# A change to a kernel

A Trainium2 kernel in raw Bass. Each change is traced through the code before it is run; then its result is given, and at the end why.

## The inputs

From the reference program:

~~~python
D_MODEL = 1024
BATCH = 1
SEQ = 512
DEPTH = 2
N_MIXERS = 2
N_HYENA = (DEPTH + 1) // 2
N_RWKV = DEPTH // 2
RMS_EPS = 1e-6
HY_ORDER = 2
HY_N_PROJ = HY_ORDER + 1
HY_SHORT_CONV = 3
HY_EMB = 33
HY_BANDS = (HY_EMB - 1) // 2
HY_FILTER_WIDTH = 64
HY_DECAY_TARGET = 1e-2
HY_FAST_DECAY_PCT = 0.3
HY_SLOW_DECAY_PCT = 1.5
RW_HEAD = 64
RW_HEADS = D_MODEL // RW_HEAD
RW_DECAY_LORA = 64
RW_ICLR_LORA = 64
RW_VRES_LORA = 32
RW_GATE_LORA = 128
RW_GN_EPS = RW_HEAD * 1e-5
RW_N_LERP = 6
D_FF = ((8 * D_MODEL // 3 + 255) // 256) * 256
FFN_CONV = 3
_first_inputs = first_inputs
_narrow_inputs = first_inputs
DEPTH_2 = 1
MLA_HEADS = 4
QK_NOPE_DIM = 64
QK_ROPE_DIM = 32
V_HEAD_DIM = 64
Q_RANK = D_MODEL // 4
KV_RANK = D_MODEL // 8
ROPE_BASE = 10000.0
Q_BLOCK = 128
SG_GROUPS = 4
SG_WIDTH = D_MODEL // 4
SG_CHUNK = 128
CONV_WIDTH = D_MODEL // 4
CONV_K = 3
POOL_WINDOWS = (2, 4, 8, 16)
POOL_WIDTH = D_MODEL // 4
POOL_GROUP = POOL_WIDTH // 4
N_BRANCH = 4
EPS = 1e-6
N_MOD = 6
def setup_inputs(seed=0):
    out = dict(first_inputs(seed))
    for name, value in second_inputs(seed + 1).items():
        if name != "x":
            out[name + "_2"] = value
    for name, value in third_inputs(seed + 2).items():
        if name != "x":
            out[name + "_3"] = value
    return out
def setup_inputs(seed=0):
    import zlib
    import numpy as np
    out = dict(_drawn_inputs(seed))
    spreads = {}
    factors = {'gate_b_2': 3.44,
     'b_dw_3': 5.614,
     'g_conv_ln_3': 3.853,
     'b_conv_ln_3': 3.636,
     'g_out_attn_3': 3.644,
     'g_out_conv_3': 3.742,
     'g_norm2_3': 2.696}
    for name, (base, spread) in spreads.items():
        noise = np.random.default_rng([zlib.crc32(name.encode()), seed]).standard_normal(out[name].shape)
        drawn = base * np.exp(spread * noise) if base else spread * noise
        out[name] = jnp.asarray(drawn.astype(out[name].dtype))
    for name, factor in factors.items():
        out[name] = (out[name] * factor).astype(out[name].dtype)
    return out
~~~

## The kernel

This version passes the check below. Parts that the changes do not touch are left out, as marked.

~~~python
from contextlib import ExitStack, nullcontext
import numpy as np
import concourse.bass as bass
from concourse import mybir
F32 = mybir.dt.float32
F32R = mybir.dt.float32r
I32 = mybir.dt.int32
ACT = mybir.ActivationFunctionType
ALU = mybir.AluOpType
AX = mybir.AxisListType
P = 128
S = 512
D = 1024
DT = D // P
F1 = 2816
F1T = F1 // P
F2T = 4 * D // P
RING = 4
PARTS = 2
SLAB = 1024
BANKS = 4
NT = 66
EPS = 1e-6
NEG = -1e30
HD = 64
CH = 64
NCH = S // CH
# ... lines 28 to 61 left out
STREAM = [
    ("hy_in", 24, 1, 24), ("hy_kdft", 0, 0, 2), ("hy_udft", 0, 0, 2), ("hy_idft", 8, 0, 2), ("hy_out", 8, 1, 8),
# ... lines 64 to 67 left out
    ("in2", 16, 1, 16), ("gate2a", 16, 1, 16), ("br2_2", 8, 0, 2), ("br2_3", 8, 0, 2), ("gate2b", 16, 1, 16),
    ("br2_0", 8, 0, 2), ("br2_1", 8, 0, 2), ("out2", 8, 1, 8),
    ("ff1a_2", F2T // 2, 1, F2T // 2), ("ff2a_2", 8, 2, 16), ("ff1b_2", F2T // 2, 1, F2T // 2), ("ff2b_2", 8, 2, 16),
    ("in3a", 7, 1, 7), ("in3b", 14, 1, 14), ("v3", 4, 0, 4), ("out3", 8, 1, 8),
    ("ff1a_3", F2T // 2, 1, F2T // 2), ("ff2a_3", 8, 2, 16), ("ff1b_3", F2T // 2, 1, F2T // 2), ("ff2b_3", 8, 2, 16),
]
SPLIT = [("hy_in",), ("hy_out", "up0", "down0"), ("rw_r", "rw_k", "rw_v"), ("rw_o", "up1", "down1", "in2", "gate2a"), ("gate2b",),
         ("ff1a_2", "ff2a_2", "ff1b_2", "ff2b_2", "in3a", "in3b"),
         ("ff1a_3", "ff2a_3", "ff1b_3", "ff2b_3")]
class Stage:
    def __init__(self, name, tiles, per_tile, slabs, slab0, tile0, shared0):
        self.name, self.tiles, self.per_tile, self.slabs = name, tiles, per_tile, slabs
        self.slab0, self.tile0, self.shared0 = slab0, tile0, shared0
        self.split0 = self.run_end = None
# ... lines 82 to 89 left out
for _run in SPLIT:
    for _name in _run:
        STAGE[_name].split0, STAGE[_name].run_end = _split, STAGE[_run[-1]].slab0 + STAGE[_run[-1]].slabs
# ... lines 93 to 117 left out
class Tile:
    def __init__(self, st, j, it, body):
        self.st, self.j, self.it, self.body = st, j, it, body
        self.idx = j if it is None else it * body + j
        self.bank = (st.tile0 + j) % BANKS
    def ready(self):
        v = self.st.slab0 + (self.j + 1) * self.st.per_tile
        return v if self.it is None else self.it * (self.body * self.st.per_tile) + v
    def bank_uses(self):
        v = (self.st.tile0 + self.j) // BANKS
        return v if self.it is None else self.it * (self.body // BANKS) + v
def loop_tiles(eng, st, steps=None, body=8):
    full = st.tiles // body if st.per_tile and st.tiles >= 2 * body else 0
    peel = st.tiles - full * body if full else 0
    for j in range(peel):
        yield Tile(st, j, None, body)
    if full:
        if steps:
            steps.restart()
        with eng.Fori(0, full) as it:
            for j in range(peel, peel + body):
                yield Tile(st, j, it, body)
            if steps:
                steps.restart()
    else:
        for j in range(st.tiles):
            yield Tile(st, j, None, body)
def build(nc, d, out):
    ctx = ExitStack()
    with ctx:
        sems = {}
        def sem(name):
            if name not in sems:
                sems[name] = ctx.enter_context(nc.semaphore(name))
            return sems[name]
        def sb(name, shape, dt=F32):
            return ctx.enter_context(nc.sbuf_tensor(name, shape, dt))
        with nc.sbuf_tensor("w_high", [P, PARTS, SLAB], F32R) as w_high, \
                nc.sbuf_tensor("w_low", [P, PARTS, SLAB], F32R) as w_low:
            pass
        scratch = sb("scratch", [P, 2 * PARTS, SLAB])
        def in_arena(*tensors):
            with ExitStack() as place:
                return [place.enter_context(nc.sbuf_tensor(n, [P, tiles, S], F32R)) for n, tiles in tensors]
        _, hyH_high = in_arena(("gap8", 40), ("hyena_high", DT))
        ffG_high, ffG_low, _, ffH = in_arena(("ffn1_high", F1T), ("ffn1_low", F1T), ("gap1", 4), ("ffn1_h", 2 * DT))
        _, f_high, f_low, fH = in_arena(("gap2", 16), ("ffn2_high", F2T // 2), ("ffn2_low", F2T // 2),
                                        ("ffn2_h", 2 * DT))
        _, mixB_high, mixA_low, mixB_low, _, mixA_high = in_arena(
            ("gap5", 24), ("mix_b_high", DT), ("mix_a_low", DT), ("mix_b_low", DT), ("gap6", DT), ("mix_a_high", DT))
        _, bH = in_arena(("gap3", 48), ("in2_h", 2 * DT))
        _, H3_high, _, H3_low = in_arena(("gap4", 21), ("in3_high", DT), ("gap7", 24), ("in3_low", DT))
        _, mask2, _, sel3, _, mask3 = in_arena(("gap9", 30), ("mask2", 1), ("gap10", 4), ("sel3", 3), ("gap11", 10), ("mask3", 1))
        EYE, CAUSAL, CHUNKED = slice(0, P), slice(P, 2 * P), slice(2 * P, 2 * P + 64)
        def round_masks_act(a, masks):
            a.go(nc.scalar.activation(masks[:, 0, EYE], ident, ACT.Copy))
            a(nc.scalar.activation(masks[:, 0, P:2 * P + 64], const("causal", 0, P + 64), ACT.Copy))
        arena = sb("arena", [P, NT, S])
        ring = sb("ring", [P, RING, SLAB])
        X = sb("X", [P, DT, S])
        with nc.sbuf_tensor("h_low", [P, DT, S], F32R) as h_low:
            pass
        H = sb("H", [P, DT, S])
        root = sb("root", [P, S])
        par = sb("par", [P, NPAR])
        cst = sb("cst", [P, NCST])
        gp = ctx.enter_context(nc.psum_tensor("gp", [P, BANKS, S], F32))
# ... lines 185 to 187 left out
        def const(name, lo=0, hi=None):
            w = dict(CONSTS)[name]
            return cst[:, COFF[name] + lo:COFF[name] + (w if hi is None else hi)]
        ident, ones, bones = const("ident"), const("ones"), const("bones")
        landed = [sem(f"landed{i}") for i in range(RING)]
        slab_done = sem("slab_done")
# ... lines 194 to 202 left out
        class Count:
            def __init__(self):
                self.x = self.h = self.sums = self.sq = self.folds = self.high = 0
        def slab_wait(pe, slab, it=None, per_it=0):
            v = 16 * (slab // RING + 1)
            pe.wait_ge(landed[slab % RING], v if it is None else it * (16 * per_it // RING) + v)
        def bank_wait(pe, t):
            if t.it is not None or t.st.tile0 + t.j >= BANKS:
                pe.wait_ge(drained[t.bank], t.bank_uses())
        def stream_pe(pe, name, rhs, ksizes=None, width=P, before=None, body=8):
            st = STAGE[name]
            kt = ksizes or [DT] * st.per_tile
            for t in loop_tiles(pe, st, None, body):
                if before:
                    before(t)
                bank_wait(pe, t)
                k = 0
                for s, n in enumerate(kt):
                    slab = st.slab0 + t.j * st.per_tile + s
                    slab_wait(pe, slab, t.it, t.body * st.per_tile)
                    for i in range(n):
                        last = nc.tensor.matmul(gp[0:width, t.bank, :], ring[:, slab % RING, i * P:i * P + width],
                                                rhs(k, t), start=(k == 0), stop=(k == sum(kt) - 1))
                        k += 1
                    last.then_inc(slab_done, 1)
        high_ready, low_ready = sem("high_ready"), sem("low_ready")
        def split_act(act, slab, st, it=None, per_it=0):
            v = 16 * (slab // RING + 1)
            act.wait_ge(landed[slab % RING], v if it is None else it * (16 * per_it // RING) + v)
            nc.scalar.activation(w_high[:, slab % PARTS, :], ring[:, slab % RING, :], ACT.Copy).then_inc(high_ready, 1)
        def split_first_act(act, name):
            st = STAGE[name]
            for s in range(PARTS):
                split_act(act, st.slab0 + s, st)
        def split_ahead_act(act, t):
            st, per = t.st, t.st.per_tile
            for s in range(per):
                slab = st.slab0 + t.j * per + s
                if t.it is None and slab + PARTS >= st.run_end:
                    continue
                act.wait_ge(slab_done, slab + 1 if t.it is None else t.it * (t.body * per) + (slab + 1))
                split_act(act, slab + PARTS, st, t.it, t.body * per)
        def split_stage_act(act, a, name, body=8):
            for t in loop_tiles(act, STAGE[name], a, body):
                split_ahead_act(act, t)
        def split_pool(pool, g, run, lo=0, hi=None):
            st = STAGE[run[0]]
            n = (sum(STAGE[name].slabs for name in run) if hi is None else hi) - lo
            slab0, split0, body = st.slab0 + lo, st.split0 + lo, 8
            def low(slab, count):
                pool.wait_ge(high_ready, count)
                nc.gpsimd.tensor_tensor(w_low[:, slab % PARTS, :], ring[:, slab % RING, :], w_high[:, slab % PARTS, :],
                                        ALU.subtract).then_inc(low_ready, 1)
            if n >= body:
                with pool.Fori(0, n // body) as it:
                    for j in range(body):
# ... lines 259 to 286 stand in the diff
            return lambda k: tensor[:, base + k, :]
        h_made, h_high = sem("dft_ready"), sem("spec_read")
        def high_act(act, a, high, shift=None, keep=False):
            for k in range(DT):
                n_act.h += 1
                act.wait_ge(h_made, n_act.h)
                bias = None if shift is None else pcol("b_ada3", shift * DT + k)
                if keep:
                    a(nc.scalar.activation(H[:, k, :], H[:, k, :], ACT.Identity, bias=bias))
                if bias is None or keep:
                    nc.scalar.activation(high(k), H[:, k, :], ACT.Copy).then_inc(h_high, 1)
                else:
                    nc.scalar.activation(high(k), H[:, k, :], ACT.Identity, bias=bias).then_inc(h_high, 1)
        def split_h_dve(dve, v, high, low, make, shift=None):
            def lower(k):
                dve.wait_ge(h_high, n_dve.high + k + 1)
                if shift is None:
                    nc.vector.tensor_tensor(low(k), H[:, k, :], high(k).bitcast(F32), ALU.subtract).then_inc(h_ready, 1)
                else:
                    nc.vector.scalar_tensor_tensor(out=low(k), in0=H[:, k, :], scalar=pcol("b_ada3", shift * DT + k),
                                                   in1=high(k).bitcast(F32), op0=ALU.add,
# ... lines 308 to 314 left out
            n_dve.high += DT
            n_dve.h += DT
        def split_norm_dve(dve, v, gain, parts, g0=0):
# ... lines 318 to 320 left out
            split_h_dve(dve, v, tiles_of(parts), tiles_of(parts, DT), lambda k: nc.vector.scalar_tensor_tensor(
                out=H[:, k, :], in0=X[:, k, :], scalar=pcol(gain, g0 + k), in1=root[:], op0=ALU.mult, op1=ALU.mult))
        def split_gain_act(k, gain, g0, high):
            nc.scalar.activation(high(k), X[:, k, :], ACT.Copy, scale=pcol(gain, g0 + k))
        def split_gain_dve(k, gain, g0, high, low):
            nc.vector.scalar_tensor_tensor(out=low(k), in0=X[:, k, :], scalar=pcol(gain, g0 + k),
                                           in1=high(k).bitcast(F32), op0=ALU.mult, op1=ALU.subtract).then_inc(h_ready, 1)
        def residual_gain_act(act, a, name, gain, g0, high, sq):
            base = n_act.x - DT
            def made(k):
                act.wait_ge(x_ready, base + k + 1)
                split_gain_act(k, gain, g0, high)
                nc.scalar.activation(sq(k), X[:, k, :], ACT.Square).then_inc(sq_ready, 1)
            n_act.x += DT
            for t in loop_tiles(act, STAGE[name], a):
                split_ahead_act(act, t)
# ... lines 337 to 339 left out
        def residual_gain_dve(dve, v, name, bias, gain, g0, high, low, sq):
            def made(k):
                dve.wait_ge(sq_ready, n_dve.sq + k + 1)
                split_gain_dve(k, gain, g0, high, low)
                if k:
                    fold_dve(v, sq, k)
            for t in loop_tiles(dve, STAGE[name], v):
                consume_wait(dve, t)
                x = X[:, t.j, :]
                v.go(nc.vector.tensor_tensor(x, gp[:, t.bank, :], x, ALU.add) if bias is None else
# ... lines 350 to 358 left out
        def inverse_root(act, a, scale, eps, bank=0, into=None):
# ... lines 360 to 379 left out
        def consume_wait(eng, t):
            st = t.st
            if st.per_tile:
                eng.wait_ge(slab_done, t.ready())
            elif t.j < st.tiles - 1:
                eng.wait_ge(shared_done, st.shared0 + t.j + 1)
            else:
                eng.wait_ge(slab_done, st.slab0 + st.slabs)
# ... lines 388 to 465 left out
        def h_before(pe):
            n_pe.h += DT
            need = n_pe.h
            def before(t):
                if t.j == 0:
                    pe.wait_ge(h_ready, need)
# ... lines 472 to 529 left out
        def kdft_wait(eng, n):
            if n % 2:
                eng.wait_ge(slab_done, STAGE["hy_kdft"].slab0 + n // 2 + 1)
            else:
                eng.wait_ge(dft_ready, n // 2 + 1)
        def udft_wait(eng, n):
            if n % 4 == 3:
                eng.wait_ge(slab_done, STAGE["hy_udft"].slab0 + n // 4 + 1)
            else:
                eng.wait_ge(dft_ready, 2 + n // 4 * 3 + n % 4 + 1)
        def hyena_pe(pe):
# ... lines 541 to 575 left out
            split_pe(pe, "hy_in", tiles_of(hyH_high), tiles_of(h_low), before=split_x, body=24, beside=beside)
# ... lines 577 to 580 left out
            for j in range(2):
                slot = (st.slab0 + j) % RING
                slab_wait(pe, st.slab0 + j)
                for c in range(2):
# ... lines 585 to 590 left out
                    for q, base in enumerate((hKS, hKS, hKD, hKD)):
                        for tk in range(2):
                            last = nc.tensor.matmul(ps[:, q, :], ring[:, slot, (2 * q + tk) * P:(2 * q + tk + 1) * P],
                                                    arena[:, base + 2 * (2 * (q % 2) + tk) + c, :],
                                                    start=(tk == 0), stop=(tk == 1))
                    last.then_inc(slab_done if c else dft_ready, 1)
            st = STAGE["hy_udft"]
            for j in range(4):
                slot = (st.slab0 + j // 2) % RING
                slab_wait(pe, st.slab0 + j // 2)
                for c in range(2):
# ... lines 602 to 607 left out
                    for q in range(2):
                        for tk in range(2):
                            lo = (j % 2) * 512 + (2 * q + tk) * P
                            last = nc.tensor.matmul(ps[:, b + q, :], ring[:, slot, lo:lo + P],
                                                    arena[:, hUT + 2 * (2 * q + tk) + c, :],
                                                    start=(tk == 0), stop=(tk == 1))
                    last.then_inc(slab_done if n % 4 == 3 else dft_ready, 1)
            st = STAGE["hy_idft"]
            for s in range(2):
                slab_wait(pe, st.slab0 + s)
            pe.wait_ge(spec_read, K_READ + 8)
            for t in loop_tiles(pe, st):
                bank_wait(pe, t)
                for s, base in enumerate((hYR, hYI)):
                    for f in range(4):
# ... lines 623 to 625 left out
                        last = nc.tensor.matmul(gp[:, t.bank, s * 256:(s + 1) * 256], y,
                                                ring[:, (st.slab0 + s) % RING, f * 256:(f + 1) * 256],
                                                start=(f == 0), stop=(f == 3))
                    if t.j == st.tiles - 1:
                        last.then_inc(slab_done, 1)
                shared_tile_done(t, last)
            split_pe(pe, "hy_out", tiles_of(hyH_high), tiles_of(h_low),
                     before=lambda k: pe.wait_ge(hy_ready, k + 1))
        def hyena_act(act, a):
            act.wait_ge(par_in, 16)
            first = STAGE["hy_in"]
            for s in range(PARTS):
                for k in range(4 * s, 4 * s + 4):
                    act.wait_ge(x_in[k // 2], 16)
                    nc.scalar.activation(hyH_high[:, k, :], X[:, k, :], ACT.Copy,
                                         scale=pcol("norm_mix", k)).then_inc(hy_copied, 1)
                split_act(act, first.slab0 + s, first)
            for k in range(DT):
                nc.scalar.activation(arena[:, hX1 + k, :], X[:, k, :], ACT.Square).then_inc(sq_ready, 1)
            n_act.x += DT
            for t in loop_tiles(act, STAGE["hy_in"], a, body=24):
                nxt = t.j + 1
                if t.j != 1:
                    split_ahead_act(act, t)
                if t.j == 0:
                    split_ahead_act(act, Tile(t.st, 1, None, t.body))
                    act.wait_ge(cst_in, 16)
                    root_act(act, a)
                if TAP0 <= nxt + 1 < TAP0 + 8:
                    n = nxt + 1 - TAP0
                    if n >= 2:
                        act.wait_ge(f_comb, n - 1)
                    nc.scalar.activation(arena[:, hDEC + n % 2, :], f_delta[:, n % 2 * S:(n % 2 + 1) * S], ACT.Exp,
                                         scale=const("ntime", n // 2, n // 2 + 1)).then_inc(f_dec, 1)
# ... lines 660 to 675 left out
            for n in range(4):
                j, c = n // 2, n % 2
                ps = (aux, gp)[c]
                kdft_wait(act, n)
                if n >= 1:
                    act.wait_ge(spec_read, n)
                for q in range(2):
                    nc.scalar.activation(arena[:, hX1 + 4 + q, :], ps[:, 2 * q, :], ACT.Copy).then_inc(hy_copied, 1)
            split_first_act(act, "hy_out")
            for t in loop_tiles(act, STAGE["hy_idft"]):
                act.wait_ge(hy_scaled, 24 + t.j + 1)
                nc.scalar.activation(hyH_high[:, t.j, :], arena[:, hU + t.j, :], ACT.Copy).then_inc(hy_copied, 1)
            residual_gain_act(act, a, "hy_out", "norm_ffn", 0, tiles_of(ffH), arena_tiles(0))
        def hyena_pool(pool, g):
            split_pool(pool, g, ("hy_in",), 0, PARTS)
            pool.dma_start(f_z, d["hy_z"]).then_inc(f_in, 16)
            pool.dma_start(f_w[0:HY_EMB, 0:HY_W], d["hy_f_w1"]).then_inc(f_in, 16)
            pool.dma_start(f_w[:, HY_W:3 * HY_W], d["hy_f_w23"]).then_inc(f_in, 16)
            pool.dma_start(f_w4, d["hy_f_w4"]).then_inc(f_in, 16)
            pool.dma_start(f_delta, d["hy_delta"]).then_inc(f_in, 16)
            split_pool(pool, g, ("hy_in",), PARTS)
            for j in range(4):
                for c in range(2):
                    n = 2 * j + c
                    t1, t2, t3, t4 = (arena[:, hX1 + 4 * (n % 2) + i, :] for i in range(4))
                    pool.wait_ge(y_terms, 2 * n + 1)
                    nc.gpsimd.tensor_tensor(arena[:, hYR + n, :], t1, t2, ALU.subtract).then_inc(yspec, 1)
                    pool.wait_ge(y_terms, 2 * n + 2)
                    nc.gpsimd.tensor_tensor(arena[:, hYI + n, :], t3, t4, ALU.add).then_inc(yspec, 1)
            split_pool(pool, g, ("hy_out", "up0", "down0"))
        def hyena_dve(dve, v):
            dve.wait_ge(par_in, 16)
            for k in range(DT):
                dve.wait_ge(hy_copied, k + 1)
                split_gain_dve(k, "norm_mix", 0, tiles_of(hyH_high), tiles_of(h_low))
# ... lines 711 to 738 left out
            for t in loop_tiles(dve, STAGE["hy_in"], v, body=24):
# ... lines 740 to 756 left out
            for n in range(4):
                j, c = n // 2, n % 2
                ps = (aux, gp)[c]
                for q, base in enumerate((hKR, hKI)):
# ... lines 761 to 763 left out
                    lo = arena[:, base + 2 * (j + 2) + c, :]
# ... lines 765 to 799 left out
            residual_gain_dve(dve, v, "hy_out", lambda i: pcol("hy_b_out", i), "norm_ffn", 0, tiles_of(ffH),
                              tiles_of(ffH, DT), arena_tiles(0))
# ... lines 802 to 805 left out
        def ffn1_pe(pe, layer):
# ... lines 807 to 810 left out
            split_pe(pe, f"down{layer}", tiles_of(ffG_high), tiles_of(ffG_low), ksizes=[8, 8, 6],
                     before=lambda k: pe.wait_ge(pair_done, layer * F1T + 2 + k + 1))
# ... lines 813 to 818 left out
        def ada_load(sp, i, it=None, per_it=0):
            if i >= 2:
                sp.wait_ge(ada_used, i - 1 if it is None else it * per_it + (i - 1))
            src = d["ada"][i] if it is None else d["ada"][per_it:][it * per_it + (i - per_it)]
            sp.dma_start(ADA_W[i % 2], src).then_inc(ada_in[i % 2], 16)
        def ada_dve(dve, v, j, it=None):
            n = 16 * (j // 2 + 1)
            dve.wait_ge(ada_in[j % 2], n if it is None else it * 64 + n)
# ... lines 827 to 986 left out
        def rwkv_pe(pe):
            folded_norm_pe(pe, arena_tiles(ffX2))
            n_pe.h += DT
            def mix_before(m):
                def before(t):
                    if t.j == 0:
                        pe.wait_ge(rw_xx, (m + 1) * DT)
# ... lines 994 to 996 left out
            for t in loop_tiles(pe, st):
                bank_wait(pe, t)
                slab_wait(pe, st.slab0 + t.j)
# ... lines 1000 to 1003 left out
                last.then_inc(slab_done, 1)
# ... lines 1005 to 1023 left out
            for m in (3, 4, 5):
                split_pe(pe, MIX_STAGE[m], *(tiles_of(x) for x in MIX_PARTS[m % 2]),
                         before=lambda k, m=m: pe.wait_ge(rw_xx, m * DT + k + 1), beside=key_norms if m == 5 else None)
# ... lines 1027 to 1029 left out
            for name in ("rw_a2", "rw_w2"):
                st = STAGE[name]
                slab_wait(pe, st.slab0)
                slot = st.slab0 % RING
                for t in loop_tiles(pe, st):
                    bank_wait(pe, t)
# ... lines 1036 to 1040 left out
                    if t.j == st.tiles - 1:
                        last.then_inc(slab_done, 1)
# ... lines 1043 to 1071 left out
            def opening(it):
# ... lines 1073 to 1235 left out
            slab_wait(pe, st.slab0)
            pe.wait_ge(rw_gn, DT)
            for t in loop_tiles(pe, st):
                if t.j < 4:
                    scales(4 + t.j)
                bank_wait(pe, t)
# ... lines 1242 to 1245 left out
                if t.j == st.tiles - 1:
                    last.then_inc(slab_done, 1)
                shared_tile_done(t, last)
            split_pe(pe, "rw_o", tiles_of(hyH_high), tiles_of(ffG_high), before=lambda k: pe.wait_ge(yg_ready, k + 1))
# ... lines 1250 to 1335 left out
        def rwkv_pool(pool, g):
            split_pool(pool, g, ("rw_r", "rw_k", "rw_v"))
            pool.wait_ge(slab_done, STAGE["rw_a2"].slab0 + 1)
# ... lines 1339 to 1377 left out
        def rwkv_dve(dve, v):
# ... lines 1379 to 1393 left out
            for m in range(1, len(MIX)):
                if m >= 2:
                    st = STAGE[MIX_STAGE[m - 2]]
                    dve.wait_ge(slab_done, st.slab0 + (m - 1 if m - 2 < 3 else st.slabs))
# ... lines 1398 to 1469 left out
            dve.wait_ge(slab_done, STAGE["rw_w2"].slab0 + 1)
# ... lines 1471 to 1552 left out
            def low(t):
# ... lines 1554 to 1573 left out
            before = []
# ... lines 1575 to 1705 left out
        def attention_pe(pe, A, beside=None):
            def score(i):
# ... lines 1708 to 1713 left out
                lo, m = u.mask
# ... lines 1715 to 1727 left out
            for i, u in enumerate(A.units):
# ... lines 1729 to 1744 left out
        def attention_act(act, A, beside=None):
# ... lines 1746 to 1751 left out
            def exp(i):
# ... lines 1753 to 1756 left out
                nc.scalar.activation(A.p(n)[:, 0:u.nk], gp[:, n % A.banks, 0:u.nk], ACT.Exp, bias=stat(n, 1),
                                     scale=A.scale if u.root is None else u.root,
# ... lines 1759 to 1766 left out
        def attention_dve(dve, v, A, beside=None):
            def maximum(i):
# ... lines 1769 to 1771 left out
                if u.root is None:
# ... lines 1773 to 1777 left out
            for i, u in enumerate(A.units):
# ... lines 1779 to 1786 left out
                    beside(i)
        relu_ready, f_ready, o_sum = sem("relu_ready"), sem("f_ready"), sem("o_sum")
        fT = 64
        F2H = F2T // 2
# ... lines 1791 to 1797 stand in the diff
        def ffn2_pool(pool, g, b):
            split_pool(pool, g, (f"ff1a_{b}", f"ff2a_{b}", f"ff1b_{b}", f"ff2b_{b}"))
        def ffn2_relu_act(act, a, b, i):
            base = F2T * (b - 2) + F2H * i
            for t in loop_tiles(act, STAGE[f"ff1{'ab'[i]}_{b}"], a):
                split_ahead_act(act, t)
# ... lines 1804 to 1807 left out
        def ffn2_square_dve(dve, v, b, i):
# ... lines 1809 to 1811 left out
            for t in loop_tiles(dve, STAGE[f"ff1{'ab'[i]}_{b}"], v):
# ... lines 1813 to 1828 left out
        RP = slice(NOPE, QKD)
# ... lines 1830 to 1838 left out
                          lambda b, h=h: VM[:, b, h * VH:(h + 1) * VH],
                          aux[(h % 2) * 64:(h % 2) * 64 + 64, 1 + h // 2, qb * P:(qb + 1) * P])
                     for h in range(MLA_H) for qb in range(4)]
        MLA = Attention(mla_units, lambda n: arena[:, 10 + n % 2, :], lambda n: arena[:, 12 + n % 2, :],
                        float(QKD) ** -0.5, 0, mask2[:, 0, EYE])
        bsq = arena_tiles(bOUT)
        def two_pool(pool, g):
            split_pool(pool, g, ("in2", "gate2a"), 0, PARTS)
            pool.wait_ge(slab_done, STAGE["in2"].slab0)
            for dst, name in ((sm[:, 0:2048], "sm2"), (SGB, "sg_b"), (RCNT, "rcnt")):
                pool.dma_start(dst, d[name]).then_inc(sm_in, 16)
            pool.dma_start(POS.bitcast(I32), d["pos"].partition_broadcast(P)).then_inc(sm_in, 16)
            split_pool(pool, g, ("in2", "gate2a"), PARTS)
            split_pool(pool, g, ("gate2b",))
            ffn2_pool(pool, g, 2)
        def two_pe(pe):
            def beside(j):
                if j == 1:
                    final_sums_pe(pe)
                if j == 6:
# ... lines 1859 to 1866 left out
            split_pe(pe, "in2", tiles_of(bH), tiles_of(bH, DT), before=h_parts_before(pe), body=16, beside=beside)
            split_pe(pe, "gate2a", tiles_of(bH), tiles_of(bH, DT))
# ... lines 1869 to 1874 left out
            def branch(b):
                pe.wait_ge((mla_out, sg_out, conv_out, pool_out)[b], 2)
                st = STAGE[f"br2_{b}"]
                for t in loop_tiles(pe, st):
                    bank_wait(pe, t)
                    for k in range(2):
                        slab = st.slab0 + k
                        if t.j == 0:
                            slab_wait(pe, slab)
                        last = nc.tensor.matmul(gp[:, t.bank, :], ring[:, slab % RING, t.j * P:(t.j + 1) * P],
                                                arena[:, bOUT + 2 * b + k, :], start=(k == 0), stop=(k == 1))
                        if t.j == st.tiles - 1:
                            last.then_inc(slab_done, 1)
# ... lines 1888 to 1897 left out
            for g in range(4):
                rows = slice((g % 2) * 64, (g % 2) * 64 + 64)
# ... lines 1900 to 1908 left out
            split_pe(pe, "gate2b", tiles_of(bH), tiles_of(bH, DT))
# ... lines 1910 to 2103 left out
            for t in loop_tiles(dve, STAGE["gate2a"], v, body=16):
# ... lines 2105 to 2172 left out
        padded = lambda lo: arena[:, lo:lo + 2, :].rearrange("p a b -> p (a b)")[:, 0:CONVK - 1 + S]
# ... lines 2174 to 2176 left out
        QPAD = [arena[:, lo:lo + 2, :].rearrange("p a b -> p (a b)")[:, 0:REACH + SHIFTS - 1] for lo in (59, 51)]
        SHIFTED = [arena[:, lo:lo + 5, :].rearrange("p a b -> p (a b)")[:, 0:4 * REACH].rearrange("p (g u) -> p g u", g=4)
                   for lo in (53, 0)]
# ... lines 2180 to 2202 left out
        half = lambda h: slice((h % 2) * 64, (h % 2) * 64 + 64)
# ... lines 2204 to 2206 left out
        q_cols = lambda qb: slice(qb * P, (qb + 1) * P)
        score_banks = lambda i: slice(2 * (i % 2), 2 * (i % 2) + 2)
# ... lines 2209 to 2231 left out
        def relus_of(table, j):
            return [n for (tile, _), heads in table.items() if tile == j for n in heads]
        TAPS = range(OWN_TAPS, CONVK - 1)
        cv_quad, cv_prod = f_comb, hy_ready
        cv_in, cv_freed = x_in[0:2], lora_ready
        CV_IN0, CV_FREED0 = 16, 3
        def three_pool(pool, g):
            run = ("in3a", "in3b")
            split_pool(pool, g, run, 0, PARTS)
            pool.wait_ge(x_ready, 7 * DT)
            pool.dma_start(ROTC, d["rotc"]).then_inc(rot_in, 16)
            pool.dma_start(ROTS, d["rots"]).then_inc(rot_in, 16)
            split_pool(pool, g, run, PARTS, 11)
            g(nc.gpsimd.memset(POOL_PAD[:, 0:CONVK - 1], 0.0))
            def product(i, pad):
                pool.wait_ge(in3_ready, in3_at(dCG + i))
                g(nc.gpsimd.tensor_tensor(pad[:, CONVK - 1:], arena[:, dCA + i, :], arena[:, dCG + i, :], ALU.mult))
            y = arena[:, dCV, :]
            for s in range(11, 21):
                split_pool(pool, g, run, s, s + 1)
# ... lines 2252 to 2272 left out
            for i in range(2):
                for q, at_ in enumerate(QUAD_AT[i]):
# ... lines 2275 to 2302 left out
        def three_pe(pe):
            norm_pe(pe, DT, Hk)
            split_ready = h_parts_before(pe)
            def before(k):
                split_ready(k)
                for b in range(4):
                    last = nc.tensor.matmul(aux[:, 1, b * AH:(b + 1) * AH], H[:, k, b * P:(b + 1) * P],
                                            par[:, POFF["iw3"] + k * AH:POFF["iw3"] + (k + 1) * AH],
                                            start=(k == 0 and b == 0), stop=(k == DT - 1), skip_group_check=True)
                if k == DT - 1:
                    last.then_inc(iw_psum, 1)
# ... lines 2314 to 2355 left out
            def beside_in3a(j, k):
                if (j, k) in IN3A_TURN:
                    turn(IN3A_TURN[j, k])
            def beside_in3b(j, k):
                if (j, k) in IN3B_TURN:
                    turn(IN3B_TURN[j, k])
                if (j, k) in IN3B_INDEX:
# ... lines 2363 to 2369 stand in the diff
                bank_wait(pe, t)
                for k in range(DT):
                    slab = st.slab0 + k // 2
                    if t.j == 0 and k % 2 == 0:
                        slab_wait(pe, slab)
# ... lines 2375 to 2380 left out
                    last = nc.tensor.matmul(gp[:, t.bank, :], H[:, k, t.j * P:(t.j + 1) * P],
                                            ring[:, slab % RING, (k % 2) * S:(k % 2 + 1) * S],
                                            start=(k == 0), stop=(k == DT - 1))
                    if t.j == st.tiles - 1 and k % 2:
                        last.then_inc(slab_done, 1)
# ... lines 2386 to 2420 left out
        def pairs_pe(pe, beside):
            def score(i):
                qb, hp, nk = qb_of(i), hp_of(i), nk_of(i)
                lo, chosen = (64, mask3[:, 0, CHUNKED]) if qb == 0 else (0, sel3[:, qb - 1, 0:nk])
# ... lines 2425 to 2477 left out
        def out3_pe(pe, channel_sum):
            st = STAGE["out3"]
            tiles = list(loop_tiles(pe, st))
# ... lines 2481 to 2485 left out
            def attention_half(t):
                bank_wait(pe, t)
                slab_wait(pe, st.slab0 + t.j)
# ... lines 2489 to 2496 left out
            for t in tiles[0:RING]:
                products(t, range(4, DT)).then_inc(slab_done, 1)
            for t in tiles[RING:]:
                bank_wait(pe, t)
                slab_wait(pe, st.slab0 + t.j)
                products(t, range(DT)).then_inc(slab_done, 1)
# ... lines 2503 to 2529 left out
            for t in loop_tiles(act, STAGE["in3a"]):
# ... lines 2531 to 2655 left out
        def modulated_norm_dve(dve, v, gain, high, low, shift=None):
# ... lines 2657 to 2661 left out
        def gated_residual_dve(dve, v, name, gate, body=8, sq=None):
# ... lines 2663 to 2814 left out
        def load_slabs(sp, lo, hi, beside=None):
            w = d["weights"]
            def straight(g):
                sp.wait_ge(slab_done, g - RING + 1)
                sp.dma_start(ring[:, g % RING, :], w[g]).then_inc(landed[g % RING], 16)
# ... lines 2820 to 2826 left out
            with sp.Fori(0, full) as it:
                for j in range(RING):
                    slot = (first + j) % RING
                    sp.wait_ge(slab_done, it * RING + (first + j - RING + 1))
                    sp.dma_start(ring[:, slot, :], groups[it, j]).then_inc(landed[slot], 16)
# ... lines 2832 to 2846 left out
        def _(sp):
            w = d["weights"]
            sp.dma_start(par[:], d["par"]).then_inc(par_in, 16)
            for k in range(DT // 2):
                sp.dma_start(X[:, 2 * k:2 * k + 2, :], d["x"][:, 2 * k:2 * k + 2, :]).then_inc(x_in[k], 16)
                if k == 0:
                    sp.dma_start(ring[:, 0, :], w[0]).then_inc(landed[0], 16)
            sp.dma_start(cst[:], d["cst"]).then_inc(cst_in, 16)
            for s in range(1, RING):
                sp.dma_start(ring[:, s, :], w[s]).then_inc(landed[s], 16)
# ... lines 2857 to 2874 left out
        def _(pool):
# ... lines 2876 to 2880 left out
        def _(pe):
# ... lines 2882 to 2884 left out
        def _(act):
# ... lines 2886 to 2889 left out
        def _(dve):
# ... lines 2891 to 2894 left out
        def _(sp):
# ... lines 2896 to 3026 left out
    for (n, _, _, s), part in zip(STREAM, out):
# ... lines 3028 to 3071 left out
        np.triu(np.ones((P, P), np.float32))], axis=1))
# ... lines 3073 to 3109 left out
~~~

## The check

Each version is built for the chip and then run in the instruction-level simulator with its race detector on. The run must end, and the outputs must be finite and agree with the reference within bounds. A version can fail by a data race, a semaphore race, a deadlock, NaN or inf, wrong values, a read of memory that it has not written, or a refusal by the build. The simulator fills memory that was never written with NaN and refuses most reads of bytes that still belong to an earlier tile. The race detector takes semaphore waits and drains, with what follows from them, as order. Queue order serves between TensorE's matmuls and transposes, except in the row-tile case below; on another engine it does not order a compute instruction's write after an earlier compute instruction's read, whatever the distance. It also counts as data races, when nothing orders them, two engines on one PSUM bank and 32-partition quadrant, reads included; two matmuls from different row tiles of one tiling mode into one bank and quadrant; and two Pool instructions in which different Q7 cores both read or both write the same 16 partitions, the cores being counted from each operand's start partition. A wait on an engine's compute instruction covers its earlier compute instructions. Most reads of SBUF or PSUM bytes last written under another tensor's name are refused, padding included.

## Change 1, to the kernel above

~~~diff
--- before.py
+++ after.py
@@ -259,28 +259,46 @@
                         low(slab0 + j, it * body + (split0 + j + 1))
             for j in range(n // body * body, n):
                 low(slab0 + j, split0 + j + 1)
-        def split_pe(pe, name, high, low, ksizes=None, before=None, body=8, beside=None, between=None):
+        def split_pe(pe, name, high, low, ksizes=None, before=None, body=8, beside=None, between=None, opening=0):
             st = STAGE[name]
             kt = ksizes or [DT] * st.per_tile
+            def low_wait(t, s):
+                j = t.j * st.per_tile + s
+                pe.wait_ge(low_ready, st.split0 + j + 1 if t.it is None else
+                           t.it * (t.body * st.per_tile) + (st.split0 + j + 1))
+            def passes(t, s, i, k):
+                if between:
+                    between(t.j, k)
+                slab, w = st.slab0 + t.j * st.per_tile + s, slice(i * P, (i + 1) * P)
+                for q, (wt, x) in enumerate(((w_high, high), (w_high, low), (w_low, high))):
+                    last = nc.tensor.matmul(gp[:, t.bank, :], wt[:, slab % RING, w], x(k), start=(k == 0 and q == 0),
+                                            stop=(k == sum(kt) - 1 and q == 2))
+                return last
+            def opened(tiles):
+                for k in range(DT):
+                    before(k)
+                    for t in tiles:
+                        if k == 0:
+                            bank_wait(pe, t)
+                            low_wait(t, 0)
+                        last = passes(t, 0, k, k)
+                        if k == DT - 1:
+                            last.then_inc(slab_done, 1)
+            if opening:
+                opened([Tile(st, j, None, body) for j in range(opening)])
             for t in loop_tiles(pe, st, None, body):
+                if t.it is None and t.j < opening:
+                    continue
                 if beside:
                     beside(t.j)
                 bank_wait(pe, t)
                 k = 0
                 for s, n in enumerate(kt):
-                    j = t.j * st.per_tile + s
-                    slab = st.slab0 + j
-                    pe.wait_ge(low_ready, st.split0 + j + 1 if t.it is None else
-                               t.it * (t.body * st.per_tile) + (st.split0 + j + 1))
+                    low_wait(t, s)
                     for i in range(n):
                         if before and t.j == 0:
                             before(k)
-                        if between:
-                            between(t.j, k)
-                        w = slice(i * P, (i + 1) * P)
-                        for q, (wt, x) in enumerate(((w_high, high), (w_high, low), (w_low, high))):
-                            last = nc.tensor.matmul(gp[:, t.bank, :], wt[:, slab % PARTS, w], x(k),
-                                                    start=(k == 0 and q == 0), stop=(k == sum(kt) - 1 and q == 2))
+                        last = passes(t, s, i, k)
                         k += 1
                     last.then_inc(slab_done, 1)
         def tiles_of(tensor, base=0):
@@ -1791,7 +1809,11 @@
         def ffn2_pe(pe, b):
             before = h_parts_before(pe)
             for i, half_ in enumerate("ab"):
-                split_pe(pe, f"ff1{half_}_{b}", tiles_of(fH), tiles_of(fH, DT), before=None if i else before)
+                if i:
+                    split_pe(pe, f"ff1{half_}_{b}", tiles_of(fH), tiles_of(fH, DT))
+                else:
+                    split_pe(pe, f"ff1{half_}_{b}", tiles_of(fH), tiles_of(fH, DT), before=before, body=16,
+                             opening=AHEAD)
                 first = F2T * (b - 2) + F2H * i + 2
                 split_pe(pe, f"ff2{half_}_{b}", tiles_of(f_high), tiles_of(f_low), ksizes=[DT] * 2,
                          before=lambda k: pe.wait_ge(f_ready, first + k + 1))
@@ -2363,7 +2385,7 @@
                     index(IN3B_INDEX[j, k])
                 if (j, k) in IN3B_STAT:
                     head_sums_of(IN3B_STAT[j, k])
-            split_pe(pe, "in3a", tiles_of(H3_high), tiles_of(H3_low), before=before, between=beside_in3a)
+            split_pe(pe, "in3a", tiles_of(H3_high), tiles_of(H3_low), before=before, between=beside_in3a, opening=AHEAD)
             split_pe(pe, "in3b", tiles_of(H3_high), tiles_of(H3_low), between=beside_in3b)
             st = STAGE["v3"]
             for t in loop_tiles(pe, st):
~~~

### Trace

1. The diff, hunk by hunk.
 - `split_pe` signature: a new `opening=0`.
 - `low_wait`: the old `low_ready` wait moved into a helper with the same expression.
 - `passes`: the three matmuls per k into `gp[:, t.bank, :]`; the weight operand becomes `wt[:, slab % RING, w]` where it was `wt[:, slab % PARTS, w]`; it also calls `between`.
 - `opened`: loops k outermost over the first `opening` tiles, with `bank_wait`, `low_wait` and a `slab_done` increment per tile.
 - Main loop: skips tiles below `opening`; uses `low_wait` and `passes`.
 - `ffn2_pe`: the first half uses `body=16, opening=AHEAD`.
 - `three_pe`: `in3a` gets `opening=AHEAD`.

2. `low_wait`. The removed lines had `j = t.j * st.per_tile + s` and a wait for `st.split0 + j + 1`, or `t.it * (t.body * st.per_tile) + (st.split0 + j + 1)` in a loop. The helper has the same two forms. For hy_in with split0 = 0, tile 0 waits for 1, tile 12 for 13, tile 23 for 24, as before. This part is neutral.

3. `body=16` for ff1a_b. The stage has F2T // 2 = 16 tiles, since F2T = 4 * 1024 // 128 = 32. In `loop_tiles`, body 8 gives full = 16 // 8 = 2 and a Fori of 2 trips. With body 16, `st.tiles >= 2 * body` is 16 >= 32, which is false, so full = 0 and sixteen tiles come out unrolled with `it` None. The thresholds are then absolute: tile 9 waits for split0 + 10, where the looped form gave 1 * 8 + (split0 + 2), the same number. `bank_uses` in the looped form gives 1 * (8 // 4) + (tile0 + 1) // 4, against (tile0 + 9) // 4, also equal. ScalarE and VectorE keep body 8, and counts do not depend on the form. Unrolling also lets `t.j < opening` be tested on a tile with `it` None, so the skip applies. This closes.

4. `opened`. Can opening tiles starve? Tile j needs `low_ready` for its own slab, which follows ScalarE's copy in `split_act`. `split_first_act` makes the first PARTS = 2 slabs of a run, and `split_ahead_act` makes slab + 2 only after `slab_done >= slab + 1`. In `opened` the `slab_done` increments come only at k == DT - 1, while every opening tile takes `low_wait` at k == 0. With two opening tiles, both slabs are already split before any increment, so the waits can be met. With three, the third would wait for a slab whose split waits for the first tile. The value of `AHEAD` is set in lines left out, so no failure is claimed from it. Each tile accumulates in its own bank, the first matmul of each has `start=True`, and consecutive tiles up to BANKS = 4 have distinct banks. `bank_wait` is taken once per tile before its first matmul. In ff1a, `before(k)` covers `h_ready` for every k before the matmuls that read it.

5. `between` and `beside` in the opening. For in3a, `passes` calls `between(t.j, k)` in k-major order, so the calls for tile 0 and tile 1 interleave. `IN3A_TURN` and `turn` lie in lines left out; nothing further can be settled here. ff1a and in3a pass no `beside`, so the skip loses none.

6. The weight operand in `passes`. Question: is `slab % RING` a legal index of the split weights? The declarations read `nc.sbuf_tensor("w_high", [P, PARTS, SLAB], F32R) as w_high` and the same for `w_low`, with `RING = 4` and `PARTS = 2`. The diff changes neither, and no hunk enlarges the tensors. Hence the middle dimension has slots 0 and 1 only.

 The writers still use the two-slot form: `split_act` writes `w_high[:, slab % PARTS, :]`, and `low` writes `w_low[:, slab % PARTS, :]` from `ring[:, slab % RING, :]`. Only ring itself has four slots.

 Run by hand for hy_in, slab0 = 0, 24 tiles of one slab each. Slab 0: writer slot 0, reader slot 0. Slab 1: writer 1, reader 1. Slab 2: writer 0, reader 2. Slab 3: writer 1, reader 3. Slab 12: 0 and 0. Slab 23: writer 1, reader 3. Every second pair asks for a slot past the dimension. Since `split_pe` serves every split stage, opening or not, the first such access is in hy_in at tile 2, before any hunk with `opening` is reached.

7. Which bytes would index 2 or 3 name? One slot is 1024 * 4 = 4096 bytes per partition. w_high holds 8192 bytes and w_low the next 8192; `scratch` of 2 * PARTS slabs is then placed over both, 16384 bytes. So `w_high[:, 2, w]` would lie on w_low slot 0, written under the name w_low by `low`. `w_low[:, 2, w]` would start at byte 16384, past scratch and into the following tensor, arena. The Trainium skill's SBUF page states that an access pattern running past its tensor's row continues along the same partition into whatever is allocated next. Neither is a weight of slab 2 under its own name.

 Does anything make these reads legitimate? No writer puts data at w_high slot 2 or w_low slot 3, and no line aliases a four-slot view under those names. The access is out of bounds whether it is stopped at the index or at the read.

8. Does some earlier fault come first? Tiles 0 and 1 of hy_in use slots 0 and 1 with unchanged waits. Tile 2 is the third tile of the first stage. Were the reads admitted, the name rule would refuse w_high slot 2 as bytes last written under w_low; the wrong products would only come along with it.

9. Weighing: the waits, banks and unrolled counts hold on the printed lines, and `AHEAD` and the in3a turns stay open. The index of step 6 fails on every schedule, in every split stage from hy_in on. The forecast is an access out of bounds of the two-slot split tensors; a refusal filed as a builder check is the lesser alternative.

Verdict before the run: it reads memory that it has not written, or goes out of bounds (chance of passing: 3 in 100).

### Result

The version was refused by the build.

~~~text
IndexError: index 2 for dimension 1 is out of range [0, 2) for [128, 2, 1024]. Note bass does not support negative indexing.
  line 2905, in _: f(pe, *args)
  line 594, in hyena_pe: split_pe(pe, "hy_in", tiles_of(hyH_high), tiles_of(h_low), before=split_x, body=24, beside=beside)
  line 301, in split_pe: last = passes(t, s, i, k)
  line 274, in passes: last = nc.tensor.matmul(gp[:, t.bank, :], wt[:, slab % RING, w], x(k), start=(k == 0 and q == 0),
~~~

## Trying a fix

Step 6 of the trace found this fault: index 2 is slab 2 of "hy_in" against PARTS = 2, through `wt[:, slab % RING, w]` in `passes`. The repair must restore `slab % PARTS` and define `AHEAD`, which the change uses without defining; two slabs are split ahead, hence PARTS.

~~~diff
--- before.py
+++ after.py
@@ -18,4 +18,5 @@
 RING = 4
 PARTS = 2
+AHEAD = PARTS
 SLAB = 1024
 BANKS = 4
@@ -272,5 +273,5 @@
                 slab, w = st.slab0 + t.j * st.per_tile + s, slice(i * P, (i + 1) * P)
                 for q, (wt, x) in enumerate(((w_high, high), (w_high, low), (w_low, high))):
-                    last = nc.tensor.matmul(gp[:, t.bank, :], wt[:, slab % RING, w], x(k), start=(k == 0 and q == 0),
+                    last = nc.tensor.matmul(gp[:, t.bank, :], wt[:, slab % PARTS, w], x(k), start=(k == 0 and q == 0),
                                             stop=(k == sum(kt) - 1 and q == 2))
                 return last
~~~

With `slab % PARTS` the reader takes the slot that `split_act` and `low` fill. `AHEAD = PARTS` opens two tiles, whose slabs are both split before any `slab_done` of the stage, so `low_wait` can be met; three would deadlock. The remaining risk is in3a, where `between` is now called for tiles 0 and 1 interleaved: a turn there that waits for tile 0's result would hang. That part rests on lines left out and is likely sound. Chance of passing: 84 in 100.

The patched version passed the check.

The run confirms that, with both edits, the waits can be met and the in3a turns bring no fault; it was not run on a chip. It tested neither edit alone. That no left-out line defines `AHEAD` rests on unprinted lines. The patch cures the fault and keeps the change, with an opening of two tiles, as many as there are slabs split ahead. Four-slot split tensors with the writers moved to `slab % RING` would be another place, given the room.

## Why change 1 failed

The rule that decides is that an index must lie within the tensor's declared shape when the build forms the access; it comes from the message. Before the change, the reader's `wt[:, slab % PARTS, w]` kept to the declared slots and agreed with the writers in `split_act` and `low`. Separately, `AHEAD` must have a value when `ffn2_pe` and `three_pe` are built, and no printed line of the failing version gives one.

On a chip. The build refuses this version, so no program exists and nothing reaches a chip.

The trace in hindsight. Step 6 found the cause exactly. Step 9 then went wrong, calling "a refusal filed as a builder check" the lesser alternative, as if the access could survive to the simulator. The addresses worked out in step 7 decide nothing, because no instruction is formed that reaches those bytes through an index of 2 or 3 into `w_high` or `w_low`. The index is a Python number applied to a declared shape while the kernel is built, because `slab` uses `t.j` and never `t.it`. That points to the build.

Step 4 says that the value of `AHEAD` is set in lines left out. No printed line shows one, and the patched version supplies it as `AHEAD = PARTS`. The uses in `ffn2_pe` and `three_pe` come after "hy_in", so the failing build never reached them. Step 4's reasoning that two opening tiles can be served agrees with the pass of the patched version; its starvation with three is sound as a conditional (not run). The in3a turns that step 5 left open brought no fault with two opening tiles.

To carry over. When a change alters the slot modulus of a reader, compare it with the tensor's declared dimension and with every writer's modulus. If the index is a build-time number past the shape, forecast a refusal by the build rather than a bad read in the simulator.
